# A change to a kernel

A Trainium2 kernel in raw Bass. Each change is traced through the code before it is run; then its result is given, and at the end why.

## The inputs

From the reference program:

~~~python
D_MODEL = 1024
BATCH = 1
SEQ = 512
DEPTH = 1
D_MIX = D_MODEL
D_A = D_MIX // 2
D_B = D_MIX - D_A
HEAD_A = 64
G_A = D_A // HEAD_A
HEAD_B = 64
H_B = D_B // HEAD_B
CHUNK = 128
DECAY_RANK = 64
ICLR_RANK = 64
LN_EPS = 1e-5
GN_EPS = 64e-5
ALPHA = (2 * DEPTH) ** 0.25
BETA = (8 * DEPTH) ** -0.25
N_COLS_A = 3 * D_A
N_COLS_B = 4 * D_B + DECAY_RANK + ICLR_RANK
N_COLS = N_COLS_A + N_COLS_B
DEPTH_2 = 2
CTX_LEN = 256
GRID_W = 64
N_MIXERS = 3
E_BRANCH = 2 * D_MODEL
MLA_HEADS = D_MODEL // 64
MLA_NOPE = 128
MLA_ROPE = 64
MLA_V = 128
MLA_WIDTH = MLA_HEADS * MLA_V
MLA_Q_RANK = D_MODEL // 4
MLA_KV_RANK = D_MODEL // 8
MLA_SPLITS = (MLA_Q_RANK, MLA_Q_RANK + MLA_KV_RANK, MLA_Q_RANK + MLA_KV_RANK + MLA_ROPE)
MLA_IN = MLA_Q_RANK + MLA_KV_RANK + MLA_ROPE + MLA_WIDTH
ROPE_BASE = 10000.0
Q_BLOCK = 128
S5_GROUP = 16
S5_GROUPS = E_BRANCH // S5_GROUP
S5_STATE = 64
S5_CHUNK = 128
DT_MIN = 0.001
DT_MAX = 0.1
CONV_WIDTH = 31
CONV_PAD = CONV_WIDTH // 2
def setup_inputs(seed=0):
    out = dict(first_inputs(seed))
    for name, value in second_inputs(seed + 1).items():
        if name != "x":
            out[name + "_2"] = value
    return out
def setup_inputs(seed=0):
    import zlib
    import numpy as np
    out = dict(_drawn_inputs(seed))
    spreads = {}
    factors = {'b_ada': 3.985,
     'ln_v_g': 8.0,
     'ln_v_b': 8.0,
     'b_spatial': 3.405,
     'w_up': 3.04,
     'k_k': 5.125,
     'k_a': 3.3,
     'gn_g': 7.695,
     'gn_b': 8.0,
     'ln_b': 2.761,
     'c_2': 2.767,
     'ctx_2': 8.0,
     'c_ctx_2': 8.0,
     'b_mod_2': 8.0,
     'mla_w_in_2': 2.946,
     'mla_q_norm_2': 8.0,
     'mla_kv_norm_2': 8.0,
     'mla_w_uq_2': 8.0,
     'mla_w_uk_2': 8.0,
     'mla_w_uv_2': 3.115,
     'mla_w_out_2': 3.155,
     's5_w_in_2': 4.412,
     's5_lam_re_2': 64.0,
     's5_lam_im_2': 64.0,
     's5_log_dt_2': 64.0,
     's5_b_re_2': 64.0,
     's5_b_im_2': 64.0,
     's5_c_re_2': 64.0,
     's5_c_im_2': 64.0,
     's5_d_2': 4.871,
     's5_w_glu_2': 4.421,
     's5_b_glu_2': 51.104,
     's5_w_out_2': 4.358}
    for name, (base, spread) in spreads.items():
        noise = np.random.default_rng([zlib.crc32(name.encode()), seed]).standard_normal(out[name].shape)
        drawn = base * np.exp(spread * noise) if base else spread * noise
        out[name] = __import__('jax').numpy.asarray(drawn.astype(out[name].dtype))
    for name, factor in factors.items():
        out[name] = (out[name] * factor).astype(out[name].dtype)
    return out
~~~

## The kernel

This version passes the check below. Parts that the changes do not touch are left out, as marked.

~~~python
import math
from contextlib import ExitStack
import numpy as np
import concourse.bass as bass
from concourse import mybir
ALU = mybir.AluOpType
ACT = mybir.ActivationFunctionType
AX = mybir.AxisListType
F32 = mybir.dt.float32
F32R = mybir.dt.float32r
P = 128
BANK = 512
D = 1024
KD = D // P
T = 512
CTX = 256
TC = T + CTX
# ... lines 18 to 31 left out
HEADS = 16
Q_RANK, KV_RANK, ROPE = 256, 128, 64
E_BRANCH = 2048
KE = E_BRANCH // P
SOFTMAX_SCALE = (128 + 64) ** -0.5
GROUPS, STATE, GS = 128, 64, 16
PAIRS = GROUPS // 2
STEP = 8
C_LAT, C_CTX = T // STEP, CTX // STEP
C_ALL = C_CTX + C_LAT
TILE_PAIRS = PAIRS // KE
TPD = 2 * TILE_PAIRS
QUADS = GROUPS // 4
TILE_QUADS = QUADS // KE
N_C_POW, N_B_POW, N_TABLE, N_B = 2 * TPD * (STEP + 1) * GS, 2 * TPD * STEP * GS, 2 * TPD * C_ALL, 2 * TPD * GS
# ... lines 47 to 133 left out
    def up(self, *step):
        self.value += 1
        if step:
            self.mark(*step)
        return self.value
def build(nc, io, known):
# ... lines 140 to 143 left out
    with memory:
        psum = memory.enter_context(nc.psum_tensor("psum", [P, 8, BANK], F32))
        pe_done = memory.enter_context(nc.semaphore("pe_done"))
        act_done = memory.enter_context(nc.semaphore("act_done"))
        dve_done = memory.enter_context(nc.semaphore("dve_done"))
# ... lines 149 to 151 left out
        pe_count, act_count = Count("pe", steps), Count("act", steps)
        dve_count, pool_count = Count("dve", steps), Count("pool", steps)
        def at(*step):
            who, count = known.get(step, ("pe", 1))
            return done[who], count
# ... lines 157 to 188 left out
        def sb(stack, name, shape):
            return stack.enter_context(nc.sbuf_tensor(name, [P] + shape, F32))
# ... lines 191 to 230 left out
        def slot_split(key):
            return ring_split[:, slot_of[key] % RING, :]
# ... lines 233 to 237 left out
        def bank(n, a=0, b=BANK):
# ... lines 239 to 368 left out
        def phase_end(engine, count, phase, mark=True):
# ... lines 370 to 376 left out
        def rounded(ap):
            return ap.bitcast(F32R)
        def split_weights(name, buffers, keys, halves=(0, 1)):
# ... lines 380 to 386 left out
            def act_part(act, u):
# ... lines 388 to 390 left out
                nc.scalar.activation(rounded(buffer(u, 0)), source(u), ACT.Copy).then_inc(act_done, 1)
                act.wait_ge(act_done, act_count.up(name, "rounded", u))
            def dve_part(dve, u):
                dve.wait_ge(*at(name, "rounded", u))
                nc.vector.tensor_tensor(rounded(buffer(u, 1)), source(u), buffer(u, 0), ALU.subtract).then_inc(dve_done, 1)
# ... lines 396 to 398 left out
            def pool_part(pool, u):
                pool.wait_ge(*at(name, "rounded", u))
                nc.gpsimd.tensor_tensor(rounded(buffer(u, 1)), source(u), buffer(u, 0), ALU.subtract).then_inc(pool_done, 1)
# ... lines 402 to 417 left out
        def split_act(act, name, split, source, k):
            nc.scalar.activation(rounded(split[:, 0, k, :]), source[:, k, :], ACT.Copy).then_inc(act_done, 1)
            act.wait_ge(act_done, act_count.up(name, "rounded", k))
        def split_dve(dve, name, split, source, k):
            dve.wait_ge(*at(name, "rounded", k))
            nc.vector.tensor_tensor(rounded(split[:, 1, k, :]), source[:, k, :], split[:, 0, k, :],
                                    ALU.subtract).then_inc(dve_done, 1)
# ... lines 425 to 489 left out
        def v_w_act(act, half):
            for j in range(4):
# ... lines 492 to 495 left out
                nc.scalar.activation(rounded(v_w_part(j, half, 0)), v_w_source(j, half), ACT.Copy).then_inc(act_done, 1)
                act_count.up("v_w", "rounded", j, half)
        def v_w_pool(pool):
            for half in range(2):
                for j in (0, 1):
                    pool.wait_ge(*at("v_w", "rounded", j, half))
                    nc.gpsimd.tensor_tensor(rounded(v_w_part(j, half, 1)), v_w_source(j, half), v_w_part(j, half, 0),
                                            ALU.subtract).then_inc(pool_done, 1)
# ... lines 504 to 506 left out
        def v_w_dve(dve, half):
            for j in (2, 3):
                dve.wait_ge(*at("v_w", "rounded", j, half))
                nc.vector.tensor_tensor(rounded(v_w_part(j, half, 1)), v_w_source(j, half), v_w_part(j, half, 0),
                                        ALU.subtract).then_inc(dve_done, 1)
# ... lines 512 to 550 left out
        up = sb(first, "up", [D_B])
# ... lines 552 to 622 left out
        def shift_dve(dve, p):
# ... lines 624 to 626 left out
            nc.vector.tensor_tensor(diff[:, :], before, now, ALU.subtract).then_inc(dve_done, 1)
# ... lines 628 to 632 left out
        def gmlp_norm(dve):
# ... lines 634 to 640 left out
            nc.vector.tensor_tensor(v3, v3, along(vstat[:, 1, :], HEAD), ALU.subtract).then_inc(dve_done, 1)
# ... lines 642 to 684 left out
        def v_gelu_act(act, tt):
            act.wait_ge(*at("in", "mm", tt))
# ... lines 687 to 690 left out
        def project_one(act, job, m):
            b = 1 + job % 5
            act.wait_ge(*at("in", "mm", job))
# ... lines 694 to 700 left out
            else:
# ... lines 702 to 706 left out
                nc.scalar.activation(prev[:, p % 2, 1:T + 1], bank(b), ACT.Copy).then_inc(act_done, 1)
# ... lines 708 to 729 left out
        def mixing_dve(dve, q):
            dve.wait_ge(*at("in", "mm", 3))
# ... lines 732 to 783 left out
        def two_banks(b, a):
            return psum[:, b:b + 2, a:a + TT * CHUNK].rearrange("p o (t c) -> p o t c", t=TT)
# ... lines 786 to 886 left out
        def prep_tm_act(act, q, tt):
# ... lines 888 to 890 left out
            nc.scalar.activation(tms[q % 2][:, tt, :, :], bank(6 + tt % 2).rearrange("p (n c) -> p n c", n=4),
                                 ACT.Copy).then_inc(act_done, 1)
# ... lines 893 to 899 left out
        def prep_decays_dve(dve, q):
            nc.vector.tensor_tensor(a_cm[:, :], g_cm[:, :], be_cm[:, :], ALU.subtract).then_inc(dve_done, 1)
            dve_count.up()
            g3 = g_cm[:, :].rearrange("p (c t) -> p c t", t=CHUNK)
            nc.vector.tensor_tensor(ke_cm[:, :].rearrange("p (c t) -> p c t", t=CHUNK),
                                    g3[:, :, CHUNK - 1:CHUNK].broadcast_to([P, NCHUNK, CHUNK]), g3,
                                    ALU.subtract).then_inc(dve_done, 1)
# ... lines 907 to 968 left out
        def product_pe(b, a, lhs, rhs):
            for c in range(NCHUNK):
                tt, odd = divmod(c, 2)
                cs = slice(c * CHUNK, (c + 1) * CHUNK)
                for e in range(2):
                    ins = nc.tensor.matmul(psum[half(odd), b + e, a + tt * CHUNK:a + (tt + 1) * CHUNK], lhs[half(e), cs], rhs[half(e), cs],
# ... lines 975 to 982 left out
        def turns(b, a, lhs, rhs):
            for tt in range(TT):
                for odd in range(2):
                    ins = nc.tensor.matmul(psum[half(odd), b, a + tt * CHUNK:a + (tt + 1) * CHUNK], lhs(half(odd), tt), rhs(half(odd), tt),
# ... lines 987 to 1015 left out
        def w_pe_(pe, q):
            for e in range(2):
# ... lines 1018 to 1020 left out
                for tt in range(TT):
                    for part in range(2):
                        for odd in range(2):
                            h = half(odd)
                            src = tms[q % 2][h, tt, 0, half(e)] if part == 0 else UA[h, 1, tt, :]
                            ins = nc.tensor.matmul(psum[h, 2 + e, tt * P + part * HEAD:tt * P + (part + 1) * HEAD], ZZ[h, 1, tt, :], src,
# ... lines 1027 to 1029 left out
        def chunk_maps_pe(pe, q):
# ... lines 1031 to 1033 left out
            for tt in range(TT):
                for odd in range(2):
                    h = half(odd)
                    for e in range(2):
                        ins = nc.tensor.matmul(psum[half(e), odd, tt * CHUNK:(tt + 1) * CHUNK], unit["W", e][h, tt, 0:HEAD],
# ... lines 1039 to 1041 left out
            for tt in range(TT):
                for odd in range(2):
                    h = half(odd)
                    for e in range(2):
                        nc.tensor.matmul(psum[half(e), 2 + odd, tt * HEAD:(tt + 1) * HEAD], unit["W", e][h, tt, 0:HEAD],
                                         tm[h, tt, 1, half(e)], start=True, stop=True)
                for part in range(2):
                    for odd in range(2):
                        h = half(odd)
                        for e in range(2):
                            lhs, rhs = ((tm[h, tt, 1, half(e)], unit["W", e][h, tt, HEAD:P]),
                                        (tm[h, tt, 2, half(e)], tm[h, tt, 3, half(e)]))[part]
                            ins = nc.tensor.matmul(psum[half(e), 2 + odd, 256 + tt * HEAD:256 + (tt + 1) * HEAD], lhs, rhs,
# ... lines 1055 to 1057 left out
        def at_act(act, q):
            for e in range(2):
                act.wait_ge(*at("rw", q, "products"))
                nc.scalar.activation(unit["AT", e][:, :, :], tt4(Y(e)), ACT.Copy).then_inc(act_done, 1)
                act_count.up("rw", q, "AT_copied", e)
        def u_act_(act, q, level):
            for e in range(2):
                act.wait_ge(*at("rw", q, ("U", level), e))
                if level == 2:
                    nc.scalar.activation(unit["UA", e][:, :, :, :], bank(2 + e).rearrange("p (a t c) -> p a t c", a=2, t=TT),
                                         ACT.Copy).then_inc(act_done, 1)
                else:
                    nc.scalar.activation(unit["UA", e][:, 0, :, :], tt4(Y(e)), ACT.Copy).then_inc(act_done, 1)
                act.wait_ge(act_done, act_count.up("rw", q, ("U_copied", level), e))
        def w_act_(act, q):
            for e in range(2):
                act.wait_ge(*at("rw", q, "W", e))
                nc.scalar.activation(unit["W", e][:, :, :], tt4(Y(e, 0, BANK)), ACT.Copy).then_inc(act_done, 1)
                act_count.up("rw", q, "W_copied", e)
        def inject_act(act, q):
            act.wait_ge(*at("rw", q, "carry"))
            nc.scalar.activation(chunks_by_parity(inject[:, :, :]), two_banks(2, 256), ACT.Copy).then_inc(act_done, 1)
# ... lines 1080 to 1139 left out
        def state_pe(pe, q, c):
# ... lines 1141 to 1146 left out
            for e in range(2):
                ins = nc.tensor.matmul(psum[half(e), 4, c * HEAD:(c + 1) * HEAD], carry[half(e), c, :], state_at(half(e), c),
# ... lines 1149 to 1156 left out
        def y_pe_(pe, q, last_batch):
# ... lines 1158 to 1160 left out
            for tt in range(TT):
                for part in range(2):
                    for odd in range(2):
                        h = half(odd)
                        for e in range(2):
                            lhs, rhs = ((unit["W", e][h, tt, HEAD:P], unit["RBT", e][h, q % 2, tt, :]),
                                        (tm[h, tt, 3, half(e)], unit["RKT", e][h, q % 2, tt, :]))[part]
                            ins = nc.tensor.matmul(psum[half(e), 4 + odd, tt * CHUNK:(tt + 1) * CHUNK], lhs, rhs,
# ... lines 1169 to 1171 left out
            for c in range(1, NCHUNK):
                tt, odd = divmod(c, 2)
                for e in range(2):
                    ins = nc.tensor.matmul(psum[half(e), 4 + odd, tt * CHUNK:(tt + 1) * CHUNK], state_at(half(e), c),
# ... lines 1176 to 1179 left out
        def y_act_(act, q):
            act.wait_ge(*at("rw", q, "y"))
            nc.scalar.activation(by_parity(rkvg[:, q, :]), two_banks(4, 0), ACT.Copy).then_inc(act_done, 1)
# ... lines 1183 to 1240 left out
        def vec_copy_act(act, n):
            act.wait_ge(*at("vec", n, "rows"))
            nc.scalar.activation(vec_row[:, n % 4, :], vec_bank(n, 0, P), ACT.Copy).then_inc(act_done, 1)
# ... lines 1244 to 1529 left out
        ln1 = LayerNorm("ln1", xT, T, sq, stat, lambda k: col("ln_g", k), lambda k: col("ln_b", k), eps[:, 0:1], 7, 6)
        o1.close()
        first.close()
        def both(b):
            return flat((b + 1) * BANK - CTX, (b + 1) * BANK + T)
        def parts_of(b):
            return [(flat((b + 1) * BANK - CTX, (b + 1) * BANK), 0, CTX), (flat((b + 1) * BANK, (b + 1) * BANK + T), CTX, T)]
# ... lines 1537 to 1543 stand in the diff
        early_part = lambda a, n: early[:, a:a + n]
        ml = ExitStack()
        gate2 = sb(ml, "gate2", [KE, TC])
        at_qn = ExitStack()
        table_made = sb(at_qn, "table_made", [4, N_TABLE])
        at_qn.close()
        qn = sb(ml, "qn", [2, TC])
        at_ckv = ExitStack()
        ckv_low = sb(at_ckv, "ckv_low", [TC])
        at_ckv.close()
        ckv = sb(ml, "ckv", [TC])
        ckv_tm = sb(ml, "ckv_tm", [6, P])
        kr = sb(ml, "kr", [TC])
        q_nope = sb(ml, "q_nope", [TC])
        at_q_abs = ExitStack()
        q_abs_low = sb(at_q_abs, "q_abs_low", [2, TC])
        at_q_abs.close()
        q_abs = sb(ml, "q_abs", [2, TC])
        q_pos = sb(ml, "q_pos", [2, T])
        o_lat = sb(ml, "o_lat", [TC])
        prob0 = sb(ml, "prob0", [TC])
        area = sb(ml, "area", [2 * N_C_POW])
        power = sb(ml, "power", [2, NPD, STEP + 1])
        b_factor = sb(ml, "b_factor", [2, NPD])
        turn8 = sb(ml, "turn8", [NPD])
        dve_tmp = sb(ml, "dve_tmp", [2 * PAIRS // KE * (STEP + 1) * GS])
        at_ctxT = ExitStack()
        ctx_high = sb(at_ctxT, "ctx_high", [KD, CTX])
        at_ctxT.close()
        ctxT = sb(ml, "ctxT", [KD, CTX])
# ... lines 1574 to 1582 stand in the diff
        pt_lat = area[:, TC + 2 * CTX:TC + 2 * CTX + 6 * T].rearrange("p (k t) -> p k t", k=6)
        c_pow_out = [area[:, i * N_C_POW:(i + 1) * N_C_POW] for i in range(2)]
        c_in = [q_pos[:, 1, i * N_B:(i + 1) * N_B] for i in range(2)]
        b_pow_out = [area[:, i * N_B_POW:(i + 1) * N_B_POW] for i in range(2)]
        b_bar_in = [area[:, 2 * N_B_POW + i * N_B:2 * N_B_POW + (i + 1) * N_B] for i in range(2)]
        h2_flat = early_part(0, KD * TC)
        angle_out = [h2_flat[:, i * TPD * C_ALL:(i + 1) * TPD * C_ALL] for i in range(2)]
# ... lines 1590 to 1596 left out
        ckv_parts = (const_split[:, len(MASKS) * P:len(MASKS) * P + TC], ckv_low)
        c_late_out = xT[:, :, :].rearrange("p k t -> p (k t)")[:, 2 * TC:2 * TC + N_C_POW]
        c_late_part = ctxT[:, :, :].rearrange("p k t -> p (k t)")[:, 0:N_C_POW // 2]
# ... lines 1600 to 1604 left out
        def h2_dve(dve, k):
            dve.wait_ge(*at("ln1", "out", k))
            nc.vector.tensor_scalar(h2[:, k, CTX:TC], xT[:, k, :], mods[0][:, KD + k, 1:2], mods[0][:, k, 1:2],
# ... lines 1608 to 1624 left out
        def mla_in_ctx_pe(pe, m):
            need_slot(pe, ("mla_in", m))
            o, a, n = parts_of(2 * (m % 3))[0]
            for k in range(KD):
                if m == 0:
                    pe.wait_ge(*at("h2_ctx", k))
                nc.tensor.matmul(o, tile_w(("mla_in", m), k), h2[:, k, a:a + n], start=(k == 0), stop=(k == KD - 1))
        def ln1_pe(pe):
# ... lines 1633 to 1641 left out
            for k in range(KD):
                pe.wait_ge(*at("h2", k))
                for m in range(CTX_AHEAD):
                    o, a, n = parts_of(2 * (m % 3))[1]
                    ins = nc.tensor.matmul(o, tile_w(("mla_in", m), k), h2[:, k, a:a + n], start=(k == 0), stop=(k == KD - 1))
                    if k == KD - 1:
                        ins.then_inc(pe_done, 1)
                        pe_count.up("mla_in", "mm", m)
                        pe_count.mark("free", slot_of[("mla_in", m)])
# ... lines 1651 to 1654 left out
        def h2_part(part, k, a, n):
            if part == 1:
                return rounded(h2_low[:, k, a:a + n])
            return rounded(ctx_high[:, k, :] if a == 0 else x_high[:, k, :])
        def h2_high_ctx_act(act):
            act.wait_ge(*at("h2_ctx", KD - 1))
            nc.scalar.activation(rounded(ctx_high[:, :, :]), h2[:, :, 0:CTX], ACT.Copy).then_inc(act_done, 1)
            act_count.up("h2_high_ctx")
        def h2_high_act(act, k):
            act.wait_ge(x_kept, 16 * KD)
            act.wait_ge(*at("h2", k))
            nc.scalar.activation(rounded(x_high[:, k, :]), h2[:, k, CTX:TC], ACT.Copy).then_inc(act_done, 1)
            act_count.up("h2_high", k)
        def h2_low_dve(dve, k):
# ... lines 1669 to 1671 left out
            for high_part, a, n in ((ctx_high, 0, CTX), (x_high, CTX, T)):
                nc.vector.tensor_tensor(rounded(h2_low[:, k, a:a + n]), h2[:, k, a:a + n], high_part[:, k, :], ALU.subtract).then_inc(dve_done, 1)
                dve_count.up("h2_low", k)
        def mla_w_act(act, m):
            if m >= 20:
                return
            need_slot(act, ("mla_in", m))
            act.wait_ge(*at("free", slot_of[("mla_in_high", m)] - RING))
            nc.scalar.activation(rounded(slot_split(("mla_in_high", m))), slot(("mla_in", m)), ACT.Copy).then_inc(act_done, 1)
            act_count.up("mla_w", "rounded", m)
        def mla_w_dve(dve, m):
            dve.wait_ge(*at("mla_w", "rounded", m))
            nc.vector.tensor_tensor(rounded(slot_split(("mla_in", m))), slot(("mla_in", m)), slot_split(("mla_in_high", m)),
                                    ALU.subtract).then_inc(dve_done, 1)
            dve_count.up("mla_w", "rest", m)
        def mla_in_pe(pe):
            for m in range(CTX_AHEAD, 20):
                b = 2 * (m % 3)
                pe.wait_ge(*at("mla_w", "rest", m))
                pe.wait_ge(*at("mla_in", "evac", m - 3))
                for k in range(KD):
                    if m == CTX_AHEAD:
                        pe.wait_ge(*at("h2_low", k))
                    for w, x in ((0, 0), (0, 1), (1, 0)):
                        weights = rounded(slot_split(("mla_in", m) if w else ("mla_in_high", m))[:, k * P:(k + 1) * P])
# ... lines 1697 to 1700 left out
                pe_count.up("mla_in", "mm", m)
                pe_count.mark("free", slot_of[("mla_in", m)])
# ... lines 1703 to 1753 left out
        def s5_ts(dve, o, a, x, y, op0, op1=None):
            if op1 is None:
# ... lines 1756 to 1759 left out
        def s5_rest_of_turn_dve(dve, angle, turns):
            s5_ts(dve, turns, angle, 1 / (2 * math.pi), MAGIC, ALU.mult, ALU.add)
            s5_ts(dve, turns, turns, MAGIC, None, ALU.subtract)
# ... lines 1763 to 1781 left out
        def s5_factor_dve(dve):
# ... lines 1783 to 1801 left out
            s5_tt(dve, temp[2], temp[2], temp[3], ALU.subtract)
# ... lines 1803 to 1813 left out
        def s5_powers_dve(dve, w):
# ... lines 1815 to 1819 left out
            s5_tt(dve, power[:, 0, :, w + 1:2 * w + 1], x, y, ALU.subtract)
# ... lines 1821 to 1849 left out
        def c_pow_dve(dve, m, step):
# ... lines 1851 to 1868 left out
            if step < STEPS_C_POW - 1:
                o, a, b, op = ((part, ci, pi, ALU.mult), (re, cr, pr, ALU.mult), (re, re, part, ALU.subtract),
# ... lines 1871 to 1873 left out
            else:
                nc.vector.scalar_tensor_tensor(out=im, in0=im, scalar=-1.0, in1=part, op0=ALU.mult,
                                               op1=ALU.subtract).then_inc(dve_done, 1)
# ... lines 1877 to 1881 left out
        def b_bar_pool(pool, j):
# ... lines 1883 to 1893 left out
            for ri, op in ((0, ALU.subtract), (1, ALU.add)):
# ... lines 1895 to 1902 left out
        def angle_pool(pool, m):
# ... lines 1904 to 1915 left out
            nc.gpsimd.tensor_scalar(whole, whole, MAGIC, None, ALU.subtract).then_inc(pool_done, 1)
            pool.wait_ge(pool_done, pool_count.up())
            nc.gpsimd.tensor_tensor(turns, turns, whole, ALU.subtract).then_inc(pool_done, 1)
# ... lines 1919 to 1938 left out
        def tables_pool(pool):
            pool.wait_ge(*at("s5", "parameters"))
            pool.wait_ge(*at("mla_in", "mm", 19))
# ... lines 1942 to 1981 left out
        def b_pow_last_dve(dve, d, step):
# ... lines 1983 to 1999 left out
            elif step == 2:
                tt(re, re, im, ALU.subtract)
# ... lines 2002 to 2006 left out
        def b_pow_dve(dve, m):
# ... lines 2008 to 2022 left out
            tt(o_re, o_re, part, ALU.subtract)
# ... lines 2024 to 2026 left out
        def mla_in_act(act):
# ... lines 2028 to 2031 left out
            for m in range(20):
                act.wait_ge(*at("mla_in", "mm", m))
                src = both(2 * (m % 3))
                if m < 2:
                    nc.scalar.activation(qn[:, m, :], src, ACT.Copy).then_inc(act_done, 1)
                    act.wait_ge(act_done, act_count.up("mla_in", "evac", m))
                elif m == 2:
                    nc.scalar.activation(ckv[:, :], src, ACT.Copy).then_inc(act_done, 1)
                    act.wait_ge(act_done, act_count.up("mla_in", "evac", m))
                elif m == 3:
                    nc.scalar.activation(q_nope[:, :], src, ACT.Copy).then_inc(act_done, 1)
                    act.wait_ge(act_done, act_count.up("mla_in", "evac", m))
                    nc.scalar.activation(sq3[:, 0, :], ckv[:, :], ACT.Square).then_inc(act_done, 1)
                    act.wait_ge(act_done, act_count.up("kv_sq"))
                    nc.scalar.activation(sq3[:, 1, :], qn[:, 0, :], ACT.Square).then_inc(act_done, 1)
                    act.wait_ge(act_done, act_count.up("q_sq", 0))
                    nc.scalar.activation(h2q, qn[:, 1, :], ACT.Square).then_inc(act_done, 1)
                    act.wait_ge(act_done, act_count.up("q_sq", 1))
                else:
                    nc.scalar.activation(gate2[:, m - 4, :], src, ACT.Silu).then_inc(act_done, 1)
                    act.wait_ge(act_done, act_count.up("mla_in", "evac", m))
# ... lines 2053 to 2062 left out
                if m == 14:
                    act.wait_ge(*at("ckv_normed"))
                    nc.scalar.activation(rounded(ckv_parts[0]), ckv[:, :], ACT.Copy).then_inc(act_done, 1)
                    act.wait_ge(act_done, act_count.up("ckv_high"))
        C_STEPS_BEHIND = {6: 5, 7: 5, 8: 6, 9: 6, 10: 5, 11: 2, 12: 1, 13: 5, 14: 5, 15: 5, 16: 5, 17: 3, 18: 4, 19: 3}
        def mla_in_dve(dve):
# ... lines 2069 to 2080 left out
            for m in range(CTX_AHEAD + 3, 20):
                mla_w_dve(dve, m)
                if m == 10:
                    dve.wait_ge(*at("mla_in", "evac", 3))
                    v.tensor_tensor(q_pos[:, 0, :], q_nope[:, CTX:TC], rope, ALU.mult).then_inc(dve_done, 1)
# ... lines 2086 to 2097 left out
                if m == 12:
# ... lines 2099 to 2101 left out
                    for i in range(2):
                        v.scalar_tensor_tensor(out=qn[:, i, :], in0=qn[:, i, :], scalar=col("q_norm", i), in1=o_lat[:, :],
                                               op0=ALU.mult, op1=ALU.mult).then_inc(dve_done, 1)
                        dve.wait_ge(dve_done, dve_count.up("qn"))
                if m == 14:
                    dve.wait_ge(*at("kr_sum"))
                    v.tensor_copy(kr[:, CTX:TC], bank(6)).then_inc(dve_done, 1)
# ... lines 2109 to 2111 left out
                if m == 17:
                    dve.wait_ge(*at("ckv_turned"))
                    v.tensor_copy(ckv_tm[:, :, :].rearrange("p (b k) c -> p b k c", b=2),
                                  psum[:, 6:8, 0:3 * P].rearrange("p b (k c) -> p b k c", k=3)).then_inc(dve_done, 1)
                    dve.wait_ge(dve_done, dve_count.up("ckv_tm"))
                    dve.wait_ge(*at("ckv_high"))
                    v.tensor_tensor(rounded(ckv_parts[1][:, :]), ckv[:, :], ckv_parts[0], ALU.subtract).then_inc(dve_done, 1)
# ... lines 2119 to 2122 left out
        def prob_of(n):
            return (prob0[:, :], prob1, dve_tmp[:, 0:TC])[n % 3]
# ... lines 2125 to 2135 left out
        def head_pe(pe, h):
            mm = nc.tensor.matmul
            def scores(u0, between=None):
# ... lines 2139 to 2145 left out
                for u in units:
# ... lines 2147 to 2149 left out
                    for q_part, c_part in ((0, 0), (0, 1), (1, 0)):
                        for o, a, m in keys(n):
                            mm(o, q_abs_of(h, u, q_part), rounded(ckv_parts[c_part][:, a:a + m]),
                               start=(q_part == 0 and c_part == 0), stop=False)
                if between is not None:
# ... lines 2155 to 2159 left out
                for i in range(1 if u0 == 0 else 2):
                    for u in units:
                        o, a, m = keys(n0 + u - u0)[i]
                        r = q_plain_of(h, u) if i == 0 else q_turned_of(h, u)
                        last[u] = mm(o, r, kr[rows_of(u), a:a + m], start=False, stop=True)
# ... lines 2165 to 2167 left out
            def turn(n):
# ... lines 2169 to 2171 left out
                if u == 0 and n // UNITS + 1 < HEADS:
                    pe.wait_ge(*at("folded", n // UNITS + 1))
# ... lines 2174 to 2180 left out
            def values(hh):
                pe.wait_ge(*at("pt", UNITS * hh + 5))
                if hh + 1 < HEADS:
                    pe.wait_ge(*at("q_pos", hh + 1))
                for o, pt, kt in ((both(0)[:, 0:CTX], pt_ctx, 2), (bank(1), pt_lat, 6)):
                    for k in range(kt):
                        ins = mm(o, ckv_tm[:, k, :], pt[:, k, :], start=(k == 0), stop=(k == kt - 1))
                ins.then_inc(pe_done, 1)
                pe_count.up("values", hh)
            def up_values(hh):
                pe.wait_ge(*at("o_lat", hh))
                for o, a, n in parts_of(0):
                    ins = mm(o, slot(("head", hh))[:, 640:768], o_lat[:, a:a + n], start=True, stop=True)
                ins.then_inc(pe_done, 1)
                pe_count.up("up_values", hh)
                pe_count.mark("free", slot_of[("head", hh)])
            def project(hh, what):
                if hh >= HEADS:
                    return
                w = slot(("head", hh))
                if what == "fold":
                    need_slot(pe, ("head", hh))
                    if hh == 0:
                        pe.wait_ge(*at("qn"))
                        pe.wait_ge(*at("ckv_tm"))
                        pe.wait_ge(*at("mla_in", "evac", 19))
                    if hh >= 2:
# ... lines 2208 to 2213 stand in the diff
                    pe.wait_ge(*at("q_abs_ctx", hh))
                    pe.wait_ge(*at("q_abs_low_ctx", hh))
                if what == "fold":
                    for k in range(2):
# ... lines 2218 to 2225 stand in the diff
                else:
                    for part in range(2):
                        if part == 1:
                            pe.wait_ge(*at("q_abs", hh))
                            pe.wait_ge(*at("q_abs_low", hh))
                        for k in range(2):
                            left = w[:, 256 + k * P + part * ROPE:256 + k * P + (part + 1) * ROPE]
                            for j in range(2):
                                ins = mm(psum[64 * j:64 * j + 64, part, 0:TILES], left, token_half(qn[:, k, :], j),
# ... lines 2235 to 2244 left out
            if h == HEADS:
# ... lines 2246 to 2258 left out
            if h > 0:
                values(h - 1)
            turn(n)
            turn(n + 1)
            scores(4, between=h - 1 if h > 0 else None)
            turn(n + 2)
# ... lines 2265 to 2270 stand in the diff
            u = n % UNITS
            keys = CTX if u < 2 else TC
            dve.wait_ge(*at("scores", n))
            v.tensor_reduce(sm[:, n % 3, 0:1], both(b)[:, 0:keys], AX.X, ALU.max).then_inc(dve_done, 1)
            dve.wait_ge(dve_done, dve_count.up())
            v.tensor_scalar(sm[:, n % 3, 1:2], sm[:, n % 3, 0:1], -SOFTMAX_SCALE, None, ALU.mult).then_inc(dve_done, 1)
            dve.wait_ge(dve_done, dve_count.up("max", n))
        def normalize_dve(dve, n):
            v = nc.vector
            keys = CTX if n % UNITS < 2 else TC
# ... lines 2281 to 2285 left out
        def exp_act(act, n):
            b = 2 + 2 * (n % 2)
            keys = CTX if n % UNITS < 2 else TC
# ... lines 2289 to 2294 left out
        def pt_act(act, n):
# ... lines 2296 to 2299 left out
            if u < 2:
                nc.scalar.activation(pt_ctx[:, :, u * P:(u + 1) * P],
                                     bank(6 + u, 0, 2 * P).rearrange("p (k c) -> p k c", k=2), ACT.Copy).then_inc(act_done, 1)
                act.wait_ge(act_done, act_count.up("pt", n))
            else:
                dst = pt_lat[:, :, (u - 2) * P:(u - 1) * P].rearrange("p (b k) c -> p b k c", b=2)
                nc.scalar.activation(dst, psum[:, 6:8, 0:3 * P].rearrange("p b (k c) -> p b k c", k=3),
                                     ACT.Copy).then_inc(act_done, 1)
                act.wait_ge(act_done, act_count.up("pt", n))
        def proj_act(act, what, h):
            if h >= HEADS:
                return
            act.wait_ge(*at("proj", {"abs": "abs_ctx", "rope": "rope_plain"}.get(what, what), h))
# ... lines 2313 to 2318 stand in the diff
                        act.wait_ge(*at("q_sq", 1))
                    if what == "q_abs":
                        act.wait_ge(*at("proj", "abs", h))
                    nc.scalar.activation(rounded(q_abs_high[:, h % 2, a:a + n]), o, ACT.Copy).then_inc(act_done, 1)
                    act.wait_ge(act_done, act_count.up(what, h))
            else:
                nc.scalar.activation(q_raw[:, h % 2, 0:TILES], bank(0, 0, TILES), ACT.Copy).then_inc(act_done, 1)
                act.wait_ge(act_done, act_count.up("q_raw", h))
        def head_act(act, h):
# ... lines 2328 to 2333 left out
            if h == HEADS:
# ... lines 2335 to 2337 left out
                return
            n = UNITS * h
            if h > 0:
                pt_act(act, n - 2)
            exp_act(act, n)
            exp_act(act, n + 1)
            if h > 0:
# ... lines 2345 to 2350 stand in the diff
                o_lat_act(act, h - 1)
            pt_act(act, n + 1)
            pt_act(act, n + 2)
            exp_act(act, n + 4)
            proj_act(act, "abs", h + 1)
            exp_act(act, n + 5)
            pt_act(act, n + 3)
            proj_act(act, "rope", h + 1)
        def o_lat_act(act, h):
            act.wait_ge(*at("values", h))
            nc.scalar.activation(o_lat[:, :], both(0), ACT.Copy).then_inc(act_done, 1)
            act.wait_ge(act_done, act_count.up("o_lat", h))
        def head_dve(dve, h):
# ... lines 2364 to 2378 left out
            def q_abs_low_of(hh):
                for (o, a, n), high_part, what in zip(parts_of(0), ("q_abs_ctx", "q_abs"), ("q_abs_low_ctx", "q_abs_low")):
                    dve.wait_ge(*at(high_part, hh))
                    nc.vector.tensor_tensor(rounded(q_abs_low[:, hh % 2, a:a + n]), o, q_abs_high[:, hh % 2, a:a + n],
                                            ALU.subtract).then_inc(dve_done, 1)
# ... lines 2384 to 2388 left out
            if h == HEADS:
# ... lines 2390 to 2394 left out
            for pair in range(3):
                if pair == 2 and h > 0:
                    gated(h - 1)
                softmax_dve(dve, n + 2 * pair)
                softmax_dve(dve, n + 2 * pair + 1)
                normalize_dve(dve, n + 2 * pair)
                if pair == 2 and h + 1 < HEADS:
                    q_abs_low_of(h + 1)
# ... lines 2403 to 2408 stand in the diff
                q_pos_of(h + 1)
        def mla_out_pe(pe):
            for m in range(KD):
                b = 2 * (m % 2)
                for i in range(2):
                    need_slot(pe, ("mla_out", 2 * m + i))
# ... lines 2415 to 2441 left out
        ln2 = LayerNorm("ln2", h2, TC, sq2, q_raw, lambda k: col("ln_g_20", k), lambda k: col("ln_b_20", k), eps[:, 2:3], 7, 5)
# ... lines 2443 to 2462 left out
        b_bar_split = early_part(B_SPLIT, 4 * TPD * GS).rearrange("p (r t e i) -> p r t e i", r=2, t=TPD, e=2)
# ... lines 2464 to 2473 left out
        h3_tmp = [ap.rearrange("p s c -> p (s c)")[:, 0:TC] for ap in (u_cm[0][:, :, :], u_t[:, 0, :, :])]
# ... lines 2475 to 2481 left out
        def s5_start_act(act):
            for u in range(4):
                u_w_act(act, u)
            for k in range(KD):
# ... lines 2486 to 2491 left out
                nc.scalar.activation(tmp3[:, :, C_CTX:C_ALL], h2[:, k, CTX:TC].rearrange("p (c s) -> p s c", s=STEP),
# ... lines 2493 to 2495 left out
                nc.scalar.activation(h3_part(0, k), h3_tmp[k % 2], ACT.Copy).then_inc(act_done, 1)
                act_count.up("s5", "hi", k)
        def ln2_out_act(act, k):
            ln2.out_act(act, k, xT[:, k, :], h2[:, k, CTX:TC])
# ... lines 2500 to 2502 left out
        def s5_start_dve(dve):
            v = nc.vector
            def rest(k):
                dve.wait_ge(*at("s5", "hi", k))
                v.tensor_tensor(h3_part(1, k), h3_tmp[k % 2], h3_part(0, k), ALU.subtract).then_inc(dve_done, 1)
# ... lines 2508 to 2571 left out
        def u_act(act, m):
# ... lines 2573 to 2578 left out
            nc.scalar.activation(u_cm[m % 2][:, :, 0:C_ALL], src, ACT.Copy).then_inc(act_done, 1)
            act_count.up()
            nc.scalar.activation(u_cm[m % 2][:, :, C_ALL:C_ALL + C_CTX], src[:, :, 0:C_CTX], ACT.Copy).then_inc(act_done, 1)
# ... lines 2582 to 2598 left out
        def b_split_act(act, m):
# ... lines 2600 to 2606 left out
            for e in range(2):
                nc.scalar.activation(b_bar_split[:, :, e::2, e, :], b_bar[:, m % 2, :, e::2, :], ACT.Copy).then_inc(act_done, 1)
# ... lines 2609 to 2611 left out
        def lags_pe(pe, m):
# ... lines 2613 to 2623 left out
            for ri in range(2):
                for e in range(2):
                    for pair in range(TILE_PAIRS):
                        for d in range(2):
                            ins = nc.tensor.matmul(lag_bank(m, d, 0, P)[32 * pair:32 * pair + 32, :],
                                                   b_bar_split[half(d), ri, 2 * pair + e, :, :],
                                                   c_pow[half(d), m % 2, ri, 2 * pair + e, d:d + STEP, :],
# ... lines 2631 to 2634 left out
        def lags_act(act, m):
# ... lines 2636 to 2640 left out
            nc.scalar.activation(lags[:, m % 2, 0:P], lag_bank(m, 1, 0, P), ACT.Copy).then_inc(act_done, 1)
            act_count.up()
            nc.scalar.activation(lags[:, m % 2, P:P + ZERO_LAG], lag_bank(m, 0, GS, P), ACT.Copy).then_inc(act_done, 1)
# ... lines 2644 to 2655 left out
        def turn_pe(pe, n):
            m, pair = divmod(n, TILE_PAIRS)
# ... lines 2658 to 2665 left out
            for e in range(2):
                for ri in range(2):
                    j = 2 * e + ri
                    powers = b_pow[:, m % 2, ri, 2 * pair + e, :, :] if m < KE - 1 else b_pow_last(ri)[:, 2 * pair + e, :, :]
# ... lines 2670 to 2675 left out
        def turn_act(act, n):
# ... lines 2677 to 2681 left out
            nc.scalar.activation(b_pow_t[:, n % 2, :, :], bank(TURN_BANK).rearrange("p (j c) -> p j c", j=4), ACT.Copy).then_inc(act_done, 1)
            act_count.up("s5", "b_pow_t", n)
        def decay_act(act, q):
# ... lines 2685 to 2688 left out
            for g in range(4):
                nc.scalar.activation(decay[q % 2][:, g, 1:C_ALL], mask("ones")[:, 1:C_ALL], ACT.Copy,
                                     scale=decay8[:, 4 * q + g:4 * q + g + 1]).then_inc(act_done, 1)
                act_count.up("s5", "decay", q)
        def u_seq(n, d, e):
            last = C_CTX + C_ALL - 1
            m, pair = divmod(n, TILE_PAIRS)
            g = 2 * pair + e
            return u_t[:, m % 2, g, 0:C_ALL] if d == 0 else u_t[:, m % 2, g, last:last - C_ALL:-1]
        X_BANKS = (2, 3)
        def x_pe(pe, q):
# ... lines 2700 to 2708 left out
            for pair in range(2):
                for e in range(2):
                    g = 2 * pair + e
                    for ri in range(2):
                        for d in range(2):
                            ins = nc.tensor.matmul(psum[half(d), X_BANKS[ri], g * C_ALL:(g + 1) * C_ALL],
                                                   b_pow_t[:, pair, 2 * e + ri, half(d)], u_seq(2 * q + pair, d, e),
# ... lines 2716 to 2718 left out
        def state_dve(dve, q, between=None):
# ... lines 2720 to 2724 left out
            x = psum[:, X_BANKS[0]:X_BANKS[1] + 1, 0:4 * C_ALL].rearrange("p r (g c) -> p r g c", c=C_ALL)
# ... lines 2726 to 2734 left out
            tt(mod_c[:, 1, :, :], x[:, 1, :, :], mod_s[:, 0, :, :], ALU.subtract, "s5", "x_read", q)
            if between is not None:
# ... lines 2737 to 2751 left out
            for d in range(2):
                for ri, op in enumerate((ALU.subtract, ALU.add)):
# ... lines 2754 to 2758 left out
        def y_pe(pe, q):
# ... lines 2760 to 2763 left out
            for pair in range(2):
                out = [psum[half(e), Y_BANK, pair * P:(pair + 1) * P] for e in range(2)]
                group = lambda e: 4 * h + 2 * pair + e
                for ri in range(2):
                    for e in range(2):
                        nc.tensor.matmul(out[e], x_in[:, ri, 2 * pair + e, :], c_pow[:, m % 2, ri, group(e), 0:STEP, :],
                                         start=(ri == 0), stop=False)
                if h == 0 and pair == 0:
# ... lines 2772 to 2777 left out
        def y_act(act, q):
# ... lines 2779 to 2783 left out
            for e in range(2):
                nc.scalar.activation(turned[:, h, e, :, :, :], psum[half(e), Y_BANK, 0:2 * P].rearrange("p (a t i) -> p a t i", a=2, t=STEP),
                                     ACT.Copy).then_inc(act_done, 1)
# ... lines 2787 to 3090 left out
        def _(sp):
# ... lines 3092 to 3115 left out
            for n, (tensor, i, floats, _) in enumerate(stream):
# ... lines 3117 to 3130 left out
                if n == slot_of[("mla_in", 0)]:
                    sp.wait_ge(*at("mixT", KD - 1))
                    sp.dma_start(ctxT[:, :, :], io["ctxT"]).then_inc(ctx_loaded, 16)
                if n == slot_of[("mla_in", 4)]:
# ... lines 3135 to 3137 left out
                if n == slot_of[("head", HEADS - 1)] + RING:
                    sp.wait_ge(*at("scores", UNITS * HEADS - 1))
# ... lines 3140 to 3346 left out
    o["mla_in"] = tiles(w, KD)
# ... lines 3348 to 3391 left out
~~~

## The check

Each version is built for the chip and then run in the instruction-level simulator with its race detector on. The run must end, and the outputs must be finite and agree with the reference within bounds. A version can fail by a data race, a semaphore race, a deadlock, NaN or inf, wrong values, a read of memory that it has not written, or a refusal by the build. The simulator fills memory that was never written with NaN and refuses most reads of bytes that still belong to an earlier tile.

## Change 1, to the kernel above

~~~diff
--- before.py
+++ after.py
@@ -1537,7 +1537,7 @@
         NPD = 2 * PAIRS
         decay8 = sb(layers, "decay8", [NPD])
         at_early = ExitStack()
-        h2_low = sb(at_early, "h2_low", [KD, TC])
+        early_split = sb(at_early, "early_split", [KE * T])
         at_early.close()
         early = sb(layers, "early", [KE * T])
         h3_gain = sb(layers, "h3_gain", [2, KD, 2])
@@ -1574,9 +1574,13 @@
         lam = dve_tmp[:, 6 * NPD:9 * NPD].rearrange("p (k n) -> p k n", k=3)
         temp = [dve_tmp[:, i * NPD:(i + 1) * NPD] for i in range(6)]
         h2 = early_part(0, KD * TC).rearrange("p (k t) -> p k t", k=KD)
+        h2_low = early_split[:, 0:KD * TC].rearrange("p (k t) -> p k t", k=KD)
         q_raw = early_part(KD * TC, 2 * TC).rearrange("p (k t) -> p k t", k=2)
         B_SPLIT = (KD + 2) * TC
         folded = early_part(B_SPLIT, 2 * P).rearrange("p (k c) -> p k c", k=2)
+        qn_high = early_split[:, 2400:2400 + 2 * TC].rearrange("p (k t) -> p k t", k=2)
+        qn_low = [early_split[:, 4352:4352 + TC], ctx_high[:, :, :].rearrange("p k t -> p (k t)")[:, N_C_POW // 2:N_C_POW // 2 + TC]]
+        folded_low = early_split[:, B_SPLIT:B_SPLIT + 2 * P].rearrange("p (k c) -> p k c", k=2)
         sm = early_part(B_SPLIT + 2 * P, 12).rearrange("p (k c) -> p k c", k=3)
         prob1 = area[:, 0:TC]
         pt_ctx = area[:, TC:TC + 2 * CTX].rearrange("p (k t) -> p k t", k=2)
@@ -2208,6 +2212,9 @@
                         pe.wait_ge(*at("pt", UNITS * (hh - 1) - 2))
                 if what == "abs":
                     pe.wait_ge(*at("folded", hh))
+                    if hh >= 1:
+                        pe.wait_ge(*at("folded_low", hh))
+                        pe.wait_ge(*at("qn_low", 1))
                     if hh >= 2:
                         pe.wait_ge(*at("gated", hh - 2))
                 if what == "rope":
@@ -2218,8 +2225,16 @@
                         ins = mm(bank(6 + k, 3 * P, 4 * P), w[:, k * P:(k + 1) * P], w[:, 512:640], start=True, stop=True)
                 elif what == "abs":
                     for o, a, n in parts_of(0):
-                        for k in range(2):
-                            ins = mm(o, folded[:, k, :], qn[:, k, a:a + n], start=(k == 0), stop=(k == 1))
+                        if hh == 0:
+                            for k in range(2):
+                                ins = mm(o, folded[:, k, :], qn[:, k, a:a + n], start=(k == 0), stop=(k == 1))
+                        else:
+                            for k in range(2):
+                                for left, right in ((folded_high(hh), qn_high), (folded_high(hh), qn_low), (folded_low, qn_high)):
+                                    ins = mm(o, rounded(left[:, k, :]), rounded(right[k][:, a:a + n]) if right is qn_low else
+                                             rounded(right[:, k, a:a + n]),
+                                             start=(k == 0 and left is not folded_low and right is qn_high),
+                                             stop=(k == 1 and left is folded_low))
                         if a == 0:
                             ins.then_inc(pe_done, 1)
                             pe_count.up("proj", "abs_ctx", hh)
@@ -2265,6 +2280,24 @@
             project(h + 1, "abs")
             turn(n + 3)
             project(h + 1, "rope")
+        def folded_high(h):
+            return slot_split(("head", h))[:, 768:1024].rearrange("p (k c) -> p k c", k=2)
+        def qn_high_act(act):
+            act.wait_ge(*at("qn"))
+            act.wait_ge(*at("mla_in", "mm", 19))
+            nc.scalar.activation(rounded(qn_high), qn[:, :, :], ACT.Copy).then_inc(act_done, 1)
+            act_count.up("qn_high")
+        def qn_low_dve(dve):
+            dve.wait_ge(*at("qn_high"))
+            for k in range(2):
+                nc.vector.tensor_tensor(rounded(qn_low[k]), qn[:, k, :], qn_high[:, k, :], ALU.subtract).then_inc(dve_done, 1)
+                dve_count.up("qn_low", k)
+        def head_rests_dve(dve, h):
+            if h >= HEADS:
+                return
+            dve.wait_ge(*at("folded_high", h))
+            nc.vector.tensor_tensor(rounded(folded_low), folded[:, :, :], folded_high(h), ALU.subtract).then_inc(dve_done, 1)
+            dve_count.up("folded_low", h)
         def softmax_dve(dve, n):
             v = nc.vector
             b = 2 + 2 * (n % 2)
@@ -2313,6 +2346,9 @@
             if what == "fold":
                 nc.scalar.activation(folded[:, :, :], psum[:, 6:8, 3 * P:4 * P], ACT.Copy).then_inc(act_done, 1)
                 act.wait_ge(act_done, act_count.up("folded", h))
+                if h >= 1:
+                    nc.scalar.activation(rounded(folded_high(h)), folded[:, :, :], ACT.Copy).then_inc(act_done, 1)
+                    act_count.up("folded_high", h)
             elif what == "abs":
                 for (o, a, n), what in zip(parts_of(0), ("q_abs_ctx", "q_abs")):
                     if h == 0:
@@ -2345,6 +2381,8 @@
                 pt_act(act, n - 1)
             proj_act(act, "fold", h + 1)
             exp_act(act, n + 2)
+            if h == 0:
+                qn_high_act(act)
             pt_act(act, n)
             exp_act(act, n + 3)
             if h > 0:
@@ -2403,6 +2441,10 @@
                 if pair == 1 and late_here:
                     c_pow_steps_dve(dve, late + 1, late + 3)
                 normalize_dve(dve, n + 2 * pair + 1)
+                if pair == 1:
+                    head_rests_dve(dve, h + 1)
+                if pair == 1 and h == 0:
+                    qn_low_dve(dve)
                 if pair == 0 and late_here:
                     c_pow_steps_dve(dve, late, late + 1)
             if h + 1 < HEADS:
~~~

### Trace

1. The hunks in order.
 - Hunk 1 replaces `h2_low` (`[KD, TC]`, 6144 floats) by `early_split` (`[KE * T]`, 8192 floats), opened and closed just before `early`.
 - Hunk 2 makes `h2_low` a view of `early_split`. It adds `qn_high` (2400 to 3936), `qn_low[0]` (4352 to 5120), `qn_low[1]` (`ctx_high` 1152 to 1920) and `folded_low` (7680 to 7936).
 - Hunk 3 adds PE waits on `folded_low` and `qn_low` for `hh >= 1`.
 - Hunk 4 turns the "abs" product into three F32R products per `k` for `hh >= 1`, in banks 0 and 1.
 - Hunk 5 adds the helpers. `folded_high(h)` lies in the head's ring slot, 768 to 1024.
 - Hunks 6 and 7 add ACT work: `folded_high` after `folded`, and `qn_high` once in head 0.
 - Hunk 8 adds DVE work after `normalize_dve(dve, n + 2 * pair + 1)` in pair 1.

2. Space. `early_split` closes before `early` opens with the same 8192 floats, so nothing is added at the peak. `early_split` and `early` share their bytes from offset 0, as `h2_low` and `early` did.

3. Bounds. `qn_high` needs 2 * 768 = 1536 floats and ends at 3936. `qn_low[0]` ends at 5120, below `q_raw` at 6144. In `ctx_high` (8 * 256 = 2048), 1152 + 768 = 1920 fits, and it starts where `c_late_part` (0 to `N_C_POW // 2` = 1152) ends. `folded_low` runs from `B_SPLIT` = 7680 to 7936, and `sm` starts at 7936.

4. `folded_low` covers exactly the bytes of `folded`. Does the subtraction destroy something still needed? It runs in place, element on element: `tensor_tensor(rounded(folded_low), folded[:, :, :], folded_high(h), ...)`. The in-place overlap has equal shape and order, so each element is read before its own write. `tensor_tensor` has no 2-port mode according to the Trainium skill's VectorE page, so the overlap caveat about split halves does not reach it. ACT reads `folded` for `folded_high` first, and DVE waits `folded_high`. Later only the split is read, because for `hh >= 1` the product names `folded_high(hh)` and `folded_low`. Head 0 has no split and still reads `folded`.

5. Can ACT overwrite those bytes for the next head too early? Head 2's `folded` follows `proj fold 2` from PE, which PE issues after "abs" of head 1. Matmuls complete in program order, as the skill's TensorE page says, so the count covers the reads by "abs". PE in turn waited `folded_low(1)` before them, so the DVE write is ordered as well.

6. `folded_high(h)` sits in `slot_split(("head", h))[:, 768:1024]`. The printed head reads of the slot are `w[:, k * P:...]` (0 to 256), 256 to 512, 512 to 640 and 640 to 768. Nothing printed uses 768 to 1024. The slot is 1024 wide, since `mla_in` cuts it into 8 pieces of 128.
 The write for head 1 follows `proj fold 1`, which PE issues after `need_slot(pe, ("head", hh))`. The load therefore landed and the former occupant was freed. The slot is freed only by `pe_count.mark("free", slot_of[("head", hh)])` in `up_values`, on PE after "abs" of that head. Head 15 follows the same route. The stream line that sets the DMA width of a head is left out, but a full-width load would also be over before `need_slot`.

7. Who writes `qn_high` and when? ACT, after `qn` and `("mla_in", "mm", 19)`. Count 19 covers every PE read of `h2_low`, `ctx_high` and `x_high`. DVE's reads of `h2` came before `h2_low`, on which PE waited. ACT's own reads of `h2` came before that. So the old contents at 2400 to 3936 are dead. `qn_low` waits `qn_high`, and so inherits the same point for 4352 to 5120 and for `ctx_high`.

8. Does another writer use these ranges during the heads? `tables_pool` also starts after `mm 19`. The printed `angle_out` takes 2 * 8 * 96 = 1536 floats, 0 to 1536, clear of 2400. Further views in lines 1590 to 1596 and the bodies at 1942 to 1981 are left out. No printed line puts anything into 2400 to 3936, 4352 to 5120 or `ctxT` 1152 to 1920. `c_late_out` is in `xT`, `c_pow_out` and `b_pow_out` in `area`.

9. PE reads. "abs" for head 1 waits `folded`, `folded_low(1)` and `qn_low(1)`. The DVE count for `qn_low(1)` lies above that for `qn_low(0)`, so both are complete. The DVE waits cover `qn_high` and `folded_high`, and order reaches PE through them. Every new operand is written before it is read, and under the name it is read by.

10. Accumulation flags, traced for one part. k=0: (`folded_high`, `qn_high`) start True; (`folded_high`, `qn_low`) False; (`folded_low`, `qn_high`) False. k=1: the first two neither, the last stop True. The tests `is qn_high` and `is folded_low` compare the same stored objects. Six products form one group per bank, 256 columns in bank 0 and 512 in bank 1. The sum is high*high + high*low + low*high, which omits only low*low.
 Builder rules: both operands are `rounded`, and `early_split`, `ctx_high` and the ring's split name are written here through `rounded`. `qn_low` is a list and is indexed `right[k][:, a:a + n]`, its own branch. ACT and DVE work in SBUF only, with equal shapes.

11. Deadlock in head 0 (n=0). PE runs `turn(0)`, `turn(1)`, `scores(4)`, `turn(2)`, then "abs" 1, which waits for DVE after `normalize(3)`. That needs `exp(3)`. ACT's order is exp 0, exp 1, fold 1, exp 2, `qn_high`, pt 0, exp 3. pt 0 needs `turn(0)`, which PE has already issued, and scores 3 precede the turns. DVE's `softmax(2)`, `softmax(3)` and `normalize(2)` need no "abs". Fold 1 precedes `turn(0)`, since `turn` waits `folded` of the next head at u = 0. No cycle closes.

12. Middle head, h=7, n=42: "abs" 8 waits `gated` 6, which DVE does at the start of pair 2, after `head_rests_dve`. `gated` needs `up_values(6)`, which PE places in `scores(4, between=6)`, before "abs". ACT's `o_lat_act(6)` needs only `values(6)`, issued first. `q_abs_low_of(8)` stands after `normalize(46)`, so it does not block the new step. Last: h=14 serves head 15; h=15 returns at `h >= HEADS`.

13. Same-engine neighbours. `folded_high` on ACT reads `folded` after `act.wait_ge(act_done, act_count.up("folded", h))`. The next ACT instruction does not use its result. On DVE, `folded_low` and `qn_low` feed only PE. Semaphores rise by one each, in FIFO order.

14. After the heads, `h2` and `early` are reused by `ln2` and the S5 part. The last read of `qn_high` is "abs" 15 in head 14, ahead of the output product on PE, so the later users follow it.

15. Weighing. No fault emerges from the printed lines. The riskiest new access is the write of `qn_high` and `qn_low` over dead `h2` bytes next to the Pool tables. It is closed on the reader side by `act.wait_ge(*at("mla_in", "mm", 19))`, and on the table side by the printed 0 to 1536 of `angle_out`, with the left-out views as the remaining doubt. The forecast is that the check is passed.

Verdict before the run: it passes the check (chance of passing: 76 in 100).

### Result

The version passed the check. It also gave the right result on a Trainium2 chip.

## Why change 1 passed

A near version failed with a data race:

~~~text
PsumBankConflict: PSUM bank conflict (core 0): DVE READ(psum) and the earlier PE WRITE(psum) both use PSUM bank 6, partitions 0-31, and nothing orders them: the earlier instruction is PE instruction #4562 and engine DVE is only synchronized with PE instructions through #4541.
Prior Instruction I-6326 :  PE Matmult out=[dt.float32@psum_set+3328:[[4096, 128], [1, 128]]] in=[dt.float32@const_set:[[2632, 128], [1, 128]], dt.float32@dve_tmp_set+256:[[1152, 128], [1, 128]]] start_tensor_calc=True stop_tensor_calc=True is_transpose=True tile_size=(128, 128) tile_position=(0, 0) 
[cut]
~~~

From that version to this one (the hunks that bear on the fault; 4 others are left out):

~~~diff
--- before.py
+++ after.py
@@ -2297,6 +2296,6 @@
             if h >= HEADS:
                 return
-            dve.wait_ge(*at("folded", h))
-            nc.vector.tensor_tensor(rounded(folded_low(h)), psum[:, 6:8, 3 * P:4 * P], folded_high, ALU.subtract).then_inc(dve_done, 1)
+            dve.wait_ge(*at("folded_high", h))
+            nc.vector.tensor_tensor(rounded(folded_low), folded[:, :, :], folded_high(h), ALU.subtract).then_inc(dve_done, 1)
             dve_count.up("folded_low", h)
         def softmax_dve(dve, n):
@@ -2346,7 +2345,9 @@
             act.wait_ge(*at("proj", {"abs": "abs_ctx", "rope": "rope_plain"}.get(what, what), h))
             if what == "fold":
-                nc.scalar.activation(folded[:, :, :] if h == 0 else rounded(folded_high), psum[:, 6:8, 3 * P:4 * P],
-                                     ACT.Copy).then_inc(act_done, 1)
+                nc.scalar.activation(folded[:, :, :], psum[:, 6:8, 3 * P:4 * P], ACT.Copy).then_inc(act_done, 1)
                 act.wait_ge(act_done, act_count.up("folded", h))
+                if h >= 1:
+                    nc.scalar.activation(rounded(folded_high(h)), folded[:, :, :], ACT.Copy).then_inc(act_done, 1)
+                    act_count.up("folded_high", h)
             elif what == "abs":
                 for (o, a, n), what in zip(parts_of(0), ("q_abs_ctx", "q_abs")):
~~~

The easiest break was the bank that holds the fold product. PE writes it to columns 384 to 512 of banks 6 and 7, and `turn` soon transposes probabilities into the same banks. ACT alone empties it here, with `nc.scalar.activation(folded[:, :, :], psum[:, 6:8, 3 * P:4 * P], ACT.Copy)`. For unit 0 the printed turn wait, `pe.wait_ge(*at("folded", n // UNITS + 1))`, holds PE until that read has finished.

The near version let DVE read the bank as well, in `tensor_tensor(rounded(folded_low(h)), psum[:, 6:8, 3 * P:4 * P], folded_high, ...)`, behind `folded` only. The same count let both PE's turns and DVE's read go on, and nothing ordered that read against the later transposes. The message shows this for a later unit's turn, since unit 0 fills only columns 0 to 256: PE #4562, `is_transpose=True`, writes at 3328, which is bank 6, column 256, while DVE knows PE only through #4541. The columns are disjoint, but the skill's PSUM page makes bank × quadrant the unit of collision, and the message applies it.

Now DVE waits on `folded_high` and subtracts `folded_high(h)` from `folded[:, :, :]`, both in SBUF, so the pair is gone. The SBUF copy brings its own reuse hazard: `folded_low` overwrites `folded` in place. ACT writes `folded` for the next head only after that head's fold, which PE issues after the "abs" that waited on `folded_low`.

The trace in hindsight. The deciding words are in step 10, "ACT and DVE work in SBUF only", too brief for the main risk: bank 6 is never named there as shared with the transposes. Step 11 does quote the wait on `folded` in `turn`, but for deadlock. Steps 4 and 5 close the in-place reuse properly.

The doubt about table views that steps 8 and 15 leave open is settled for the simulator by its pass and, for the values, by the correct chip run. Step 6 rests on the unprinted definitions of `slot` and `ring_split` and on the head's unprinted stream line. Steps 11 and 12 rest partly on unprinted bodies: the place of the fold, `normalize_dve`, and the use of `between`.

To carry over. When a remainder is formed from a matmul result, check which engines read its PSUM bank and whether each of those reads is ordered against the next PE write to any column of that bank × quadrant, whichever of the two comes first; a wait on one reader does not cover a second for which that reader has not itself waited.
